# A change to a kernel

A Trainium2 kernel in raw Bass. Each change is traced through the code before it is run; then its result is given, and at the end why.

## The inputs

From the reference program:

~~~python
D_MODEL = 1024
BATCH = 1
SEQ = 128
DEPTH = 2
DEC_BATCH = 1
DEC_SEQ = 512
PAST_LEN = 128
GRID_W = 64
N_SSM_LAYERS = (DEPTH + 1) // 2
N_ATTN_LAYERS = DEPTH // 2
EPS = 1e-6
F_FLOOR = 1e-30
SSD_D_INNER = D_MODEL
SSD_HEAD_DIM = 64
SSD_HEADS = SSD_D_INNER // SSD_HEAD_DIM
SSD_GROUPS = 2
SSD_HPG = SSD_HEADS // SSD_GROUPS
SSD_STATE = 128
SSD_XBC = SSD_D_INNER + 2 * SSD_GROUPS * SSD_STATE
SSD_CONV = 3
SSD_CHUNK = 128
HG_D = D_MODEL
HG_HEAD_DIM = 128
HG_HEADS = HG_D // HG_HEAD_DIM
HG_CHUNK = 32
SSM_IN = SSD_D_INNER + SSD_XBC + 2 * SSD_HEADS + 5 * HG_D
ATTN_HEADS = 16
ATTN_KV_HEADS = 4
ATTN_GROUP = ATTN_HEADS // ATTN_KV_HEADS
ATTN_HEAD_DIM = D_MODEL // ATTN_HEADS
ATTN_IN = (ATTN_HEADS + 2 * ATTN_KV_HEADS) * ATTN_HEAD_DIM
ATTN_BLOCK = 128
ROPE_THETA = 10000.0
FFN_DIM = 2816
FFN_CONV = 3
kernel_name = 'hybrid_ssd_hgrn2_gqa_diffusion_step'
~~~

The reference program's inputs, by name, type and shape:

~~~text
x_prompt: float32 [1, 128, 1024]
x_sample: float32 [1, 512, 1024]
cache_k: float32 [1, 1, 4, 128, 64]
cache_v: float32 [1, 1, 4, 128, 64]
state_ssd: float32 [1, 1, 2, 16, 64, 128]
state_hgrn: float32 [1, 1, 2, 8, 128, 128]
c: float32 [1, 1024]
c_ctx: float32 [1024]
ada_w: float32 [2, 1024, 6144]
ada_b: float32 [2, 6144]
norm_g: float32 [2, 4, 1024]
ssm_w_in: float32 [1, 1024, 7712]
ssd_conv_w: float32 [1, 3, 1536]
ssd_conv_b: float32 [1, 1536]
ssd_dt_bias: float32 [1, 2, 16]
ssd_a_log: float32 [1, 2, 16]
ssd_d: float32 [1, 16]
ssd_norm_g: float32 [1, 1024]
hg_lb_logits: float32 [2, 1, 1024]
hg_norm_g: float32 [1, 1024]
ssm_w_out: float32 [1, 2048, 1024]
attn_w_qkv: float32 [1, 1024, 1536]
attn_q_norm: float32 [1, 64]
attn_k_norm: float32 [1, 64]
attn_w_out: float32 [1, 1024, 1024]
ffn_w_up: float32 [2, 1024, 5632]
ffn_conv_w: float32 [2, 3, 5632]
ffn_conv_b: float32 [2, 5632]
ffn_w_down: float32 [2, 2816, 1024]
~~~

## The kernel

This version passes the check below. Parts that the changes do not touch are left out, as marked.

~~~python
from contextlib import ExitStack
import numpy as np
import concourse.bass as bass
from concourse import mybir
F32 = mybir.dt.float32
F32R = mybir.dt.float32r
U8 = mybir.dt.uint8
ALU = mybir.AluOpType
ACT = mybir.ActivationFunctionType
AX_X = mybir.AxisListType.X
P = 128
D_MODEL = 1024
KT = D_MODEL // P
SAMPLE, PROMPT = 512, 128
NT = SAMPLE + PROMPT
HALF = NT // 2
SEQS = ((0, SAMPLE, 1), (SAMPLE, NT, 0))
# ... lines 18 to 24 left out
LEVELS = 7
# ... lines 26 to 34 left out
ADA_RING = 2
N_ADA = 2 * 6 * KT
ADA_W = 2 * D_MODEL
ADA_ROUNDS = N_ADA * P // ADA_W
ADA_BIG = KT - ADA_RING
CP = NT + 1
UP = NT + 3
_SMALL = [("cond", KT * 2), ("ada_b", N_ADA), ("norm_g", 2 * 4 * KT), ("sconv_w", 3 * 12), ("sconv_b", 12),
          ("fconv_w", 2 * 3 * 44), ("fconv_b", 2 * 44), ("ssd_g", KT), ("hg_g", KT), ("ssd_d", KT),
          ("lb", 2 * KT), ("q_g", 1), ("k_g", 1), ("dt_b", 32), ("a_log", 32)]
SMALL = {}
# ... lines 46 to 51 left out
def plan():
# ... lines 53 to 63 left out
    def ffn(layer):
        done = 0
        for p, ks in enumerate(FFN_PARTS):
            while done < min(ks.stop + 1, FFN_T):
                full("gate", (layer, done))
                full("val", (layer, done))
                done += 1
            part(f"ffn{layer}", p)
# ... lines 72 to 100 left out
TILES, N_SLOTS = plan()
LAST_TILE = {}
for _t, (_k, _i, _kts) in enumerate(TILES):
    for _s, _, _ in _kts:
        LAST_TILE[_s] = _t
MID_SLOTS = [_s for _s in range(N_SLOTS) if TILES[LAST_TILE[_s]][2][-1][0] != _s]
MID_COUNT = {_s: _n + 1 for _n, _s in enumerate(MID_SLOTS)}
FIRST_OF = {}
for _t, (_k, _i, _kts) in enumerate(TILES):
    FIRST_OF.setdefault(_k, _t)
    FIRST_OF.setdefault((_k, _i[0] if isinstance(_i, tuple) else _i), _t)
    FIRST_OF.setdefault((_k, _i), _t)
# ... lines 113 to 118 stand in the diff
    if s < S_LATE:
        return s - W_EARLY if s >= W_EARLY else None
    n = s - S_LATE
    x = W_LATE - W_EARLY
    return None if n < x else S_LATE - 1 if n == x else S_LATE - 2 if n == x + 1 else s - W_LATE
def prep_plan():
    at, now = {}, T_OG + KT - 2
    for s in range(S_LATE, N_SLOTS):
        before = slot_before(s)
# ... lines 128 to 158 left out
N_ADALN0, N_HG, N_SSD, N_QK = 0, 1, 9, 10
# ... lines 160 to 175 left out
def hybrid_step(nc, x, x_tok, cond_small, consts, masks8, rope, s_ssd, s_hg, cache_k, cache_v, wstream, wada,
                y_out, k_out, v_out, ssd_out, hg_out):
    yssd_dram = nc.dram_tensor("yssd_scratch", [P, KT * NT], F32).ap()
    with ExitStack() as ctx:
        def sb(name, shape, dt=F32, stack=ctx):
            return stack.enter_context(nc.sbuf_tensor(name, shape, dt))
        def sem(name):
            return ctx.enter_context(nc.semaphore(name))
# ... lines 184 to 191 left out
        hh = sb("hh", [P, KT, NT], F32R)
        with ExitStack() as ph:
            av = sb("av", [P, TT, KV_HEADS * HD], F32, ph)
        hl = sb("hl", [P, KT, NT], F32R)
        ybuf = sb("ybuf", [P, KT, NT])
        sq = sb("sq", [P, 2, NT + 2])
        rtb = sb("rtb", [P, 2 * NT])
        rt, rb = rtb[:, 0:NT], rtb[:, NT:2 * NT]
        ygs = rtb[:, 0:D_MODEL]
        with ExitStack() as ph:
            _ = sb("wk01", [P, 2, NT + 4], F32, ph)
            hg6 = sb("hg6", [P, 2, NT + 4], F32R, ph)
        wk = sb("wk", [P, 4, NT + 4])
        cm = sb("cm", [P, 8, P])
        m8 = sb("m8", [P, 2 * LEVELS * 64 + P], U8)
        small = sb("small", [P, N_SMALL])
        mod = sb("mod", [P, N_ADA, 2])
        condT = sb("condT", [P, KT, 32])
        scal = sb("scal", [P, 6, KT, 2])
# ... lines 211 to 215 left out
        wkf = flat(wk[:])
        junk = flat(sq[:])[:, 0:D_MODEL]
        gbc = adaring[:].rearrange("p (c n) -> p c n", c=2)
        def par(name, a=None, b=None):
            lo, hi = SMALL[name]
            return small[:, lo:hi] if a is None else small[:, lo + a:lo + (a + 1 if b is None else b)]
# ... lines 222 to 253 left out
        tps = [tp, flat(sq[:])[:, 0:2 * HG_SET * P].rearrange("p (d h t) -> p d h t", d=2, h=HG_SET)]
        qp = wk[:, 0:2, 0:HG_SET * P].rearrange("p d (h t) -> p d h t", h=HG_SET)
        ktok = wk[:, 2:4, 0:HG_SET * P].rearrange("p d (h t) -> p d h t", h=HG_SET)
        mask_in = ybuf[:, 0:2].rearrange("p f t -> p (f t)")[:, 0:2 * LEVELS * 64 + P]
        sfin, xw = sq[:, 0, 0:512], sq[:, 1, 0:512]
        heads4 = lambda a: a.rearrange("p d (h t) -> p d h t", h=4)
        egs = [eg, heads4(wk[:, 2:4, 0:512])]
        ecs = [ec, heads4(sq[:, :, 0:512])]
        xds = [[xd[:, 0], xd[:, 1]], [rt[:, 0:512], rb[:, 0:512]]]
        cbms = [[cbm[:, 0], cbm[:, 1]], [rt[:, 512:NT], rb[:, 512:NT]]]
        xk = sb("xk", [P, TT, D_MODEL])
        xT = flat(xk[:]).rearrange("p (f t) -> p f t", f=KT)
        with ExitStack() as ph:
            adabig = sb("adabig", [P, ADA_BIG, ADA_W], F32, ph)
# ... lines 268 to 279 left out
        def pr(p, par):
            i = 2 * (p % 4) + par
            return wk[:, i, 0:NT] if i < 4 else sq[:, i - 4, 0:NT] if i < 6 else (rt, rb)[i - 6]
# ... lines 283 to 304 left out
            return pg[:, 1, 512:1024] if d else ps[:, 3, :]
        def ada_slot(n):
            if n < ADA_BIG:
                return adabig[:, n]
            return adaring[:] if n % 2 == 0 else ybuf[:, 4:8].rearrange("p f t -> p (f t)")[:, 0:ADA_W]
        def ada_row_of(r):
            return rb[:, 0:512] if r else ybuf[:, 3, 0:512]
# ... lines 312 to 318 stand in the diff
        whi_ready = sem("whi_ready")
        wlo_ready = sem("wlo_ready")
        part_used = sem("part_used")
        tile_ready = sem("tile_ready")
        tile_free = [sem(f"tile_free{i}") for i in range(2)]
        cond_ready = sem("cond_ready")
        cond_zero = sem("cond_zero")
# ... lines 326 to 328 left out
        mod_ready = sem("mod_ready")
# ... lines 330 to 334 left out
        adabig_loaded = [sem(f"adabig_loaded{i}") for i in range(ADA_BIG)]
        rt_ready = sem("rt_ready")
        r_ready = sem("r_ready")
        t_ready = sem("t_ready")
        aff_ready = sem("aff_ready")
        h_ready = sem("h_ready")
# ... lines 341 to 434 left out
        def modulated(eng, i):
            eng.wait_ge(mod_ready, -(-i // (2 * KT)))
# ... lines 437 to 453 left out
        def key_swap(r):
            return 2 * (r // 2), slice(r % 2 * HALF, (r % 2 + 1) * HALF)
# ... lines 456 to 471 left out
        def diagonal_bank(d):
            return pg[:, 0, 0:512] if d else ps[:, 0, :]
        def mod_at(layer, part, ft, c):
            i = (layer * 6 + part) * KT + ft
            return mod[:, i, c:c + 1]
        @block.sync
# ... lines 478 to 485 stand in the diff
                    return
                if n >= KT:
                    sp.wait_ge(ada_step_done, n - ADA_RING + 1)
                if n == 2 * KT + 1:
                    sp.wait_ge(yssd_out, 32)
                sp.dma_start(ada_slot(n), wada[n]).then_inc(ada_loaded[n % ADA_RING], 16)
            def load_w(s):
                if s >= RING:
                    sp.wait_ge(wlo_ready, s - RING + 1)
# ... lines 495 to 502 stand in the diff
                load_w(s)
                for n in ada_steps(s - 2):
                    load_ada(n)
            for tt in range(TT):
                sp.wait_ge(x_ready, 3 * TT + tt + 1)
                sp.dma_start(y_out[:, tt], xk[:, tt]).then_inc(y_written, 16)
            sp.wait_ge(y_written, 16 * TT)
        @block.tensor
        def _(pe):
            def ada_step(n):
                r, k = divmod(n, KT)
                w = ada_slot(n)
                if n < ADA_BIG:
                    pe.wait_ge(adabig_loaded[n], 16)
                else:
                    pe.wait_ge(ada_loaded[n % ADA_RING], 16 * ((n - ADA_BIG) // ADA_RING + 1))
                if k == 0 and r:
                    if r == 1:
                        pe.wait_ge(rt_ready, 1)
                    if r >= 3:
                        pe.wait_ge(mod_ready, r - 1)
# ... lines 524 to 537 left out
            def gemm(t, h_base=None, steps=None):
                kind, _, kts = TILES[t]
                out = tile_of(t)
                first, end = steps or (0, len(kts))
                if t >= 2 and first == 0:
                    pe.wait_ge(tile_free[t % 2], t // 2)
                for n, (s, pos, k) in list(enumerate(kts))[first:end]:
                    if n == first:
                        pe.wait_ge(wlo_ready, s + 1)
                    if h_base is not None:
                        pe.wait_ge(h_ready, h_base + k + 1)
                    for m, (a, w) in enumerate(((hh, whi), (hl, whi), (hh, wlo))):
                        for half in range(2):
                            last = nc.tensor.matmul(out[:, half], w[:, s % 2, pos, :],
                                                    a[:, k, half * HALF:(half + 1) * HALF],
                                                    start=n == 0 and m == 0, stop=n == len(kts) - 1 and m == 2)
                if end < len(kts):
                    return
                last.then_inc(tile_ready, 1)
                for n in ada_steps(t):
                    ada_step(n)
                if t in ADA_TURNS:
                    ada_turn(ADA_TURNS[t])
            def norm(n, which=ONES):
# ... lines 562 to 566 left out
                for i in range(count):
                    if n in POOLED:
                        src = rt
                    else:
                        pe.wait_ge(sq_ready, NORM_BASE[n] + i + 1)
                        src = sq[:, (NORM_BASE[n] + i) % 2]
                    for half in range(2):
                        last = nc.tensor.matmul(pn[:, half], cm[:, which, :], src[:, half * HALF:(half + 1) * HALF],
# ... lines 575 to 582 left out
            def turn(n, t, src):
                pe.wait_ge(tile_free[t % 2], t // 2 + 1)
                if n:
                    pe.wait_ge(vt_done, n)
                bank = ps[:, 0:2].rearrange("p a b -> p (a b)")
                for tt in range(TT):
                    last = nc.tensor.transpose(bank[:, tt * P:(tt + 1) * P], src[:, tt * P:(tt + 1) * P],
                                               cm[:, IDENT, :])
                last.then_inc(vt_ready, 1)
            def ssd(g, z1):
# ... lines 593 to 595 left out
                tok = lambda t: slice(t * P, (t + 1) * P)
# ... lines 597 to 607 left out
                pe.wait_ge(mod_ready, 2)
                for n, (d, t) in enumerate(SSD_STATES):
# ... lines 610 to 617 left out
                    while a < b:
                        c = min(b, (a // KT + 1) * KT)
                        gemm(z1 + a // KT, steps=(a % KT, a % KT + c - a))
# ... lines 621 to 642 left out
                for n, (t, q) in enumerate(SSD_UNITS):
# ... lines 644 to 650 left out
                    for h in range(4):
                        o = ps[64 * (h % 2):64 * (h % 2) + 64, 3, (h // 2) * P:(h // 2 + 1) * P]
                        hp = slice((4 * q + h) * SSD_P, (4 * q + h + 1) * SSD_P)
# ... lines 654 to 661 left out
            def hgrn(g):
# ... lines 663 to 677 left out
                for p, pair in enumerate(HG_PAIRS):
                    np_ = g * len(HG_PAIRS) + p
                    tok = [slice(t * P, (t + 1) * P) for t in pair]
# ... lines 681 to 733 left out
            def up(t, a, b, need=0):
# ... lines 735 to 740 left out
                hi, lo = split_pair(s)
                half = a // HALF
                out = tile_of(t)[:, half, a - half * HALF:b - half * HALF]
                for k in range(KT):
                    for m, (h, w) in enumerate(((hh, hi), (hl, hi), (hh, lo))):
# ... lines 746 to 752 left out
            def operands(stage, k):
                if stage == "out":
                    if k < KT:
                        return (*hg_pair(k), hg_ready, k + 1)
                    return hh[:, k - KT], hl[:, k - KT], hs_ready2, k - KT + 1
                if stage == "aout":
                    return hh[:, k], hl[:, k], as_ready, k + 1
                gi = (FFN_T if stage == "ffn1" else 0) + k
                return gh[:, gi % G_RING], gl[:, gi % G_RING], g_ready, gi + 1
            def mat(t):
                _, (stage, p, tt), kts = TILES[t]
# ... lines 764 to 767 left out
                tok = slice(tt * P, (tt + 1) * P)
# ... lines 769 to 771 left out
                for i, ch in order:
                    s, _, k = kts[i]
# ... lines 774 to 777 left out
                    hi, lo = split_pair(s)
                    for m, (a, w) in enumerate(((a_hi, hi), (a_hi, lo), (a_lo, hi))):
# ... lines 780 to 790 left out
            def turned_over(n, tt):
# ... lines 792 to 796 left out
                for ft in range(KT):
                    last = nc.tensor.transpose(ps[:, 2 * (q % 2) + ft // 4, ft % 4 * P:(ft % 4 + 1) * P],
                                               yt[:, tt, ft * P:(ft + 1) * P], cm[:, IDENT, :])
                last.then_inc(tp_ready, 1)
            def gates(n):
# ... lines 802 to 806 left out
                for c in range(2):
                    for ft in range(KT):
                        last = nc.tensor.transpose(ps[:, 2 * c + ft // 4, ft % 4 * P:(ft % 4 + 1) * P],
                                                   scal[:, 1, ft, c:c + 1].broadcast_to([P, P]), cm[:, IDENT, :])
# ... lines 811 to 819 left out
            def stage(name):
                for t in STAGE_TILES[name]:
                    if TILES[t][0] == "mat":
                        mat(t)
                        if name == "out" and t == FIRST_OF["mat"] + TT:
                            norm(N_SSD)
                    elif TILES[t][1][1] == 0:
                        if TILES[t][0] == "gate":
# ... lines 828 to 834 stand in the diff
                ada_step(n)
# ... lines 836 to 845 stand in the diff
            pe.wait_ge(att_zero, 1)
            pe.wait_ge(yu_done, 2 * len(SSD_UNITS))
            for g in range(2):
                for i in range(16):
                    gemm(t)
                    if i == 13 and g:
                        pe.wait_ge(o_done[1], len(HG_PAIRS))
                    if i > 12:
                        turn(4 * g + i - 12, t - 1, wk[:, (i - 13) % 2])
                    t += 1
                turn(4 * g + 4, t - 1, wk[:, 1])
                pe.wait_ge(vt_done, 4 * g + 5)
                pe.wait_ge(mod_ready, 4 + 2 * g)
                hgrn(g)
            for h in range(KT):
                gemm(t)
# ... lines 862 to 896 left out
            for i in range(2):
                turn(9 + i, FIRST_OF["av"] + i, wk[:, 2 + i])
# ... lines 899 to 923 left out
            def att_turn(p, k):
# ... lines 925 to 928 left out
                _, by_act, by_dve = att_count(p, k)
# ... lines 930 to 937 left out
            def att_pv(p, late):
# ... lines 939 to 942 left out
                _, by_act, by_dve = att_count(p + 1)
# ... lines 944 to 975 left out
        def _(act):
            chain = [0]
            prepped = [0]
            def link(ins):
                chain[0] += 1
                ins.then_inc(ach, 1)
                act.wait_ge(ach, chain[0])
            def cast(s):
                act.wait_ge(w_loaded[s % RING], 16 * (s // RING + 1))
                before = slot_before(s)
                if before in MID_COUNT:
                    act.wait_ge(part_used, MID_COUNT[before])
                elif before is not None:
                    act.wait_ge(tile_ready, LAST_TILE[before] + 1)
                nc.scalar.copy(split_pair(s)[0], flat(ring[:, s % RING])).then_inc(whi_ready, 1)
            def prep(t):
                upto = min(TILES[t][2][-1][0] + 2, S_LATE)
                for s in range(prepped[0], upto):
                    cast(s)
                prepped[0] = max(prepped[0], upto)
            def preps(t):
                for s in PREP_AT.get(t, []):
                    cast(s)
            def squares(n, src, waits, width=D_MODEL, tiles=None):
                for i in tiles or range(NORMS[n]):
                    c = NORM_BASE[n] + i
                    waits(i)
                    if c >= 2:
                        m = max(m for m in range(len(NORMS)) if NORM_BASE[m] <= c - 2)
                        if m in POOLED:
                            act.wait_ge(ac_ready, ac_count(c - 1))
                        else:
                            act.wait_ge(nsum_ready, ns_count(m) + c - 1 - NORM_BASE[m])
                    nc.scalar.activation(sq[:, c % 2, 0:NT], src(i), ACT.Square,
                                         scale=float(width) ** -0.5).then_inc(sq_ready, 1)
            def root(n):
                act.wait_ge(nsum_ready, ns_count(n + 1))
# ... lines 1013 to 1030 stand in the diff
                    act.wait_ge(ada_turned, r)
                nc.scalar.copy(ada_row_of(r), ada_bank(r)).then_inc(ada_row, 1)
            def arrived(t):
                if t in ADA_TURNS:
                    ada_copy(ADA_TURNS[t])
                act.wait_ge(tile_ready, t + 1)
            def conv_in(t, n):
# ... lines 1038 to 1041 left out
                nc.scalar.copy(wk[:, n % 2, 1:HALF + 1], a)
                nc.scalar.copy(wk[:, n % 2, HALF + 1:SAMPLE + 1], b[:, 0:SAMPLE - HALF])
                nc.scalar.copy(wk[:, n % 2, SAMPLE + 2:UP - 1], b[:, SAMPLE - HALF:]).then_inc(tile_free[t % 2], 1)
            def evac(t, dst, func=ACT.Copy, scale=1.0):
                arrived(t)
                nc.scalar.activation(two(dst), tile_of(t), func, scale=scale).then_inc(tile_free[t % 2], 1)
# ... lines 1048 to 1054 left out
            def ssd(g, z1):
# ... lines 1056 to 1058 left out
                for i in range(4):
                    if i == 0:
                        act.wait_ge(conv_done, 6 * (g + 1))
                    last = nc.scalar.activation(ybuf[:, 4 * g + i], xsT[:, i], ACT.Copy,
                                                scale=par("ssd_d", 4 * g + i))
# ... lines 1064 to 1071 left out
                for i in range(1, 4):
                    evac(z1 + i - 1, zs[:, i], ACT.Silu)
                    if i < 3:
                        prep(z1 + i)
                def step_sizes(n, d):
# ... lines 1077 to 1079 left out
                    for h in range(4):
                        c = d * 16 + HPG * g + 4 * q + h
                        last = nc.scalar.activation(rah[:, d, h], cm[:, (LE, GE)[d], :], ACT.Copy,
                                                    scale=adth[:, t, c:c + 1].bitcast(F32))
# ... lines 1084 to 1134 left out
            def stats(n, tt):
# ... lines 1136 to 1140 left out
                nc.scalar.activation(ss[:, q, 1:2], ss[:, q, 0:1], ACT.Sqrt, bias=EPS,
                                     scale=1.0 / D_MODEL).then_inc(std_ready, 1)
            def stats_x(n, tt):
# ... lines 1144 to 1147 left out
                nc.scalar.activation(ss[:, q, 3:4], ss[:, q, 2:3], ACT.Sqrt, bias=EPS,
                                     scale=1.0 / D_MODEL).then_inc(std2_ready, 1)
            def modulate(n, tt, b):
                q = n * TT + tt
                layer, which = ((0, 1), (1, 0), (1, 1))[n]
# ... lines 1153 to 1156 left out
                for ft in range(4 * b, 4 * b + 4):
                    o = q % 2 * D_MODEL + ft * P
                    last = nc.scalar.activation(wkf[:, o:o + P],
                                                ps[:, 2 * (q % 2) + ft // 4, ft % 4 * P:(ft % 4 + 1) * P],
                                                ACT.Identity, scale=scal[:, 0, ft, c:c + 1],
                                                bias=mod_at(layer, 3 * which, ft, c))
# ... lines 1163 to 1171 left out
            def up_tile(t):
                kind, (layer, k), _ = TILES[t]
                n = 12 + layer * 2 * FFN_T + 2 * k + (kind == "val")
                conv_in(t, n)
                if kind == "gate":
                    act.wait_ge(conv_ready, n + 1)
                    gi = layer * FFN_T + k
                    if gi:
                        act.wait_ge(g_ready, gi)
                    nc.scalar.activation(sq[:, 0, 0:CP], wk[:, 2 + n % 2, 0:CP], ACT.Silu).then_inc(conv_done, 1)
            def stage(name):
                n = TURN[name]
                for t in STAGE_TILES[name]:
                    kind, i, _ = TILES[t]
# ... lines 1186 to 1189 left out
                    _, p, tt = i
# ... lines 1191 to 1206 left out
                    modulate(n, TT - 1, 0)
            def ssd_norm(i):
                if i < 4:
                    squares(N_SSD, lambda f: xT[:, f], lambda f: act.wait_ge(yssd_in, 16) if f == 0 else None,
                            tiles=[2 * i, 2 * i + 1])
                if i == TT + 1:
                    root(N_SSD)
# ... lines 1214 to 1234 stand in the diff
                    nc.scalar.activation(eal[:], par("a_log"), ACT.Exp)
                    link(nc.scalar.activation(dtw[:, 2], dtw[:, 1], ACT.Exp, scale=-1.0))
                    nc.scalar.activation(dtw[:, 1], dtw[:, 2], ACT.Ln, bias=1.0).then_inc(dt_log, 1)
                    t += 1
                for i in range(6):
                    prep(t)
                    if n == 6:
# ... lines 1242 to 1245 left out
                    a, b = conv_cols(wk[:, 2 + n % 2])
# ... lines 1247 to 1250 left out
                prep(t)
# ... lines 1252 to 1254 left out
                prep(t + 1)
                ssd(g, t + 1)
                t += 4
            for g in range(2):
# ... lines 1259 to 1261 left out
                for i in range(4):
                    prep(t)
# ... lines 1264 to 1267 left out
                for d in range(2):
                    for i in range(4):
                        prep(t)
                        arrived(t)
                        nc.scalar.activation(two(fg[:, d, i]), tile_of(t), ACT.Sigmoid)
                        nc.scalar.activation(two(kg[:, d, i]), tile_of(t), ACT.Sigmoid,
                                             scale=-1.0).then_inc(tile_free[t % 2], 1)
                        t += 1
                for i in range(4):
                    prep(t)
                    if i >= 2:
                        act.wait_ge(vt_ready, 4 * g + i)
                    evac(t, wk[:, i % 2, 0:NT])
# ... lines 1281 to 1288 left out
            for h in range(KT):
                prep(t)
                preps(t)
                squares(N_HG + h, lambda i, h=h: ybuf[:, h], lambda i: None, width=P)
                if h >= 2:
                    act.wait_ge(og_done, h - 1)
                evac(t, wk[:, h % 2, 0:NT], ACT.Silu)
# ... lines 1296 to 1302 left out
            act.wait_ge(mod_ready, ADA_ROUNDS)
# ... lines 1304 to 1306 left out
            for i in range(N_HEAD_TILES + 2):
                t = t0 + i
                preps(t)
                if i < N_HEAD_TILES:
                    dst = head_tile(i)
                    evac(t, dst)
                    squares(N_QK + i, lambda _, dst=dst: dst, lambda _, t=t: act.wait_ge(*nt(t)), width=HD)
                else:
                    evac(t, wk[:, 2 + i - N_HEAD_TILES, 0:NT])
                if 1 <= i <= N_HEAD_TILES:
                    root(N_QK + i - 1)
                if 4 <= i < 4 + 2 * K_TILES:
# ... lines 1319 to 1321 left out
                    link(nc.scalar.copy(ak[HD:P, k + 1, toks], ak[HD:P, k, toks]))
# ... lines 1323 to 1330 left out
            def att_exp(p, par):
# ... lines 1332 to 1336 left out
                nc.scalar.activation(pr(p, par)[:, 0:n], scores(p, par), ACT.Exp, scale=HD ** -0.5,
                                     bias=mxs[:, p % 4, 1, par:par + 1],
# ... lines 1339 to 1356 left out
            for f in range(KT):
                act.wait_ge(ao_done, NPAIR)
                nc.scalar.copy(hh[:, f], ybuf[:, f]).then_inc(asc_ready, 1)
# ... lines 1360 to 1362 left out
        def _(dve):
            chain = [0]
            prepped = [0]
            V = nc.vector
            def link(ins):
                chain[0] += 1
                ins.then_inc(vch, 1)
                dve.wait_ge(vch, chain[0])
            def rest(s):
                dve.wait_ge(whi_ready, s + 1)
                hi, lo = split_pair(s)
                V.tensor_tensor(lo, flat(ring[:, s % RING]), hi.bitcast(F32), ALU.subtract).then_inc(wlo_ready, 1)
            def prep(t):
                upto = min(TILES[t][2][-1][0] + 2, S_LATE)
                for s in range(prepped[0], upto):
                    rest(s)
                prepped[0] = max(prepped[0], upto)
            def preps(t):
                for s in PREP_AT.get(t, []):
                    rest(s)
            def ada_bias(r):
                dve.wait_ge(ada_turned, r + 1)
                lo, hi = 2 * KT * r, 2 * KT * (r + 1)
                b = par("ada_b", lo, hi).rearrange("p (j b) -> p j b", j=4).unsqueeze(3).broadcast_to([P, 4, 4, 2])
                V.tensor_tensor(mod[:, lo:hi].rearrange("p (j b) c -> p j b c", j=4),
                                ada_bank(r).rearrange("p (b j e) -> p j b e", b=4, j=4)[:, :, :, 0:2], b,
                                ALU.add).then_inc(mod_ready, 1)
            def recip(n):
                dve.wait_ge(rt_ready, n + 1)
                V.reciprocal(rb[:], rt[:]).then_inc(r_ready, 1)
                dve.wait_ge(r_ready, n + 1)
# ... lines 1394 to 1417 stand in the diff
                if n:
                    dve.wait_ge(gt_ready, 2 * n)
                i = (layer * 6 + 3 * which + 2) * KT
                gcol = (layer * 4 + 2 * which + 1) * KT
                g = par("norm_g", gcol, gcol + KT).unsqueeze(2).broadcast_to([P, KT, 2])
                V.tensor_tensor(scal[:, 1], mod[:, i:i + KT, :], g, ALU.mult).then_inc(gate_ready, 1)
                if n < 3:
                    layer, which = divmod(n + 1, 2)
                    i = (layer * 6 + 3 * which + 1) * KT
                    gcol = (layer * 4 + 2 * which) * KT
                    g = par("norm_g", gcol, gcol + KT).unsqueeze(2).broadcast_to([P, KT, 2])
                    V.scalar_tensor_tensor(out=scal[:, 0], in0=mod[:, i:i + KT, :], scalar=1.0, in1=g,
                                           op0=ALU.add, op1=ALU.mult)
            def add_half(t, tt, ch, first=False):
                y, out = yt[:, tt, ch * 512:(ch + 1) * 512], pg[:, t % 2, ch * 512:(ch + 1) * 512]
                return V.tensor_tensor(y, y, out, ALU.add)
            def new_x(n, tt):
                q = n * TT + tt
                dve.wait_ge(std_ready, q + 1)
                link(V.reciprocal(ss[:, q, 4:5], ss[:, q, 1:2]))
# ... lines 1438 to 1440 left out
                V.scalar_tensor_tensor(out=xk[:, tt], in0=ygs, scalar=ss[:, q, 4:5], in1=xk[:, tt],
                                       op0=ALU.mult, op1=ALU.add).then_inc(x_ready, 1)
            def normed(n, tt):
                q = n * TT + tt
                dve.wait_ge(std2_ready, q + 1)
                link(V.reciprocal(ss[:, q, 5:6], ss[:, q, 3:4]))
                V.tensor_scalar(yt[:, tt], xk[:, tt], ss[:, q, 5:6], None, ALU.mult).then_inc(xn_ready, 1)
            def affine_tok(n, tt):
                q = n * TT + tt
                layer, which = divmod(n + 1, 2)
                dve.wait_ge(tp_ready, q + 1)
                for ft in range(4, KT):
                    o = q % 2 * D_MODEL + ft * P
                    last = V.tensor_scalar(wkf[:, o:o + P], ps[:, 2 * (q % 2) + 1, (ft - 4) * P:(ft - 3) * P],
                                           scal[:, 0, ft, 0:1], mod_at(layer, 3 * which, ft, 0), ALU.mult, ALU.add)
                link(last)
            def split_tok(n, tt, b):
                q = n * TT + tt
                tok = slice(tt * P, (tt + 1) * P)
# ... lines 1460 to 1463 left out
                link(V.tensor_copy(hh[:, 4 * b:4 * b + 4, tok], tmp))
                V.tensor_tensor(hl[:, 4 * b:4 * b + 4, tok], tmp, hh[:, 4 * b:4 * b + 4, tok].bitcast(F32),
                                ALU.subtract).then_inc(ht_ready, 1)
            def mat_tile(t):
                _, (name, p, tt), _ = TILES[t]
# ... lines 1469 to 1472 left out
                if left:
# ... lines 1474 to 1479 left out
                    else:
                        V.tensor_tensor(yt[:, tt], yt[:, tt], out, ALU.add).then_inc(tile_free[t % 2], 1)
# ... lines 1482 to 1503 left out
                if tt == TT - 1 and soon:
                    rest(soon[0])
                if tt >= 2:
                    split_tok(n, tt - 2, 1)
                if tt == TT - 1:
                    new_x(n, tt)
                    split_tok(n, tt - 1, 0)
                    for s in soon[1:]:
                        rest(s)
# ... lines 1513 to 1517 left out
            def pads():
                for c in (0, SAMPLE + 1, UP - 1):
                    last = V.memset(wk[:, 0:2, c:c + 1], 0.0)
                link(last)
            def conv(t, n, w, b):
                dve.wait_ge(tile_free[t % 2], t // 2 + 1)
                u, c = wk[:, n % 2], wk[:, 2 + n % 2, 0:CP]
                link(V.tensor_scalar(c, u[:, 1:CP + 1], w[1], b, ALU.mult, ALU.add))
                link(V.scalar_tensor_tensor(out=c, in0=u[:, 0:CP], scalar=w[0], in1=c, op0=ALU.mult, op1=ALU.add))
                ins = V.scalar_tensor_tensor(out=c, in0=u[:, 2:CP + 2], scalar=w[2], in1=c, op0=ALU.mult, op1=ALU.add)
                ins.then_inc(conv_ready, 1)
            def per_head(a, n):
                return a.unsqueeze(2).broadcast_to([P, a.shape[1], n])
            def ssd(g, z1):
                ns = len(SSD_STATES)
                hs = lambda d: slice(d * 16 + HPG * g, d * 16 + HPG * (g + 1))
# ... lines 1534 to 1536 left out
                link(last)
                dve.wait_ge(tr_done, 7 * (g + 1))
                dve.wait_ge(s0_in, 16 * 2 * (g + 1))
                for i, (d, t) in enumerate(SSD_STATES):
                    n = g * ns + i
                    if i in (4, 7):
                        prep(z1 + (1 if i == 4 else 2))
# ... lines 1544 to 1556 left out
                    link(V.tensor_tensor(view(st[:, d, nxt]), view(st[:, d, t]),
                                         per_head(dect[:, 2 * d + 1, t], SSD_P), ALU.mult))
                    dve.wait_ge(ls_ready, n + 1)
                    V.tensor_tensor(st[:, d, nxt], st[:, d, nxt], ps[:, 3, :], ALU.add).then_inc(st_ready, 1)
# ... lines 1561 to 1570 left out
                def add_output(n):
# ... lines 1572 to 1574 left out
                    V.tensor_tensor(y, y, ps[:, 3, 0:2 * P].rearrange("p (f t) -> p f t", f=2),
                                    ALU.add).then_inc(yu_done, 1)
# ... lines 1577 to 1579 left out
                for i, (t, q) in enumerate(SSD_UNITS):
# ... lines 1581 to 1593 left out
                    for d in range(2):
                        dve.wait_ge(ex_ready, 2 * u + d + 1)
                        V.tensor_tensor(egs[u % 2][:, d], egs[u % 2][:, d],
                                        cbms[u // 2 % 2][d].unsqueeze(1).broadcast_to([P, 4, P]),
                                        ALU.mult).then_inc(g_done, 1)
                        dve.wait_ge(exc_ready, 2 * u + d + 1)
                        V.tensor_tensor(ecs[u % 2][:, d], ecs[u % 2][:, d],
                                        bcT[:, 1, t * P:(t + 1) * P].unsqueeze(1).broadcast_to([P, 4, P]),
# ... lines 1602 to 1611 left out
            def hgrn(g):
                def decays(p):
                    np_ = g * len(HG_PAIRS) + p
                    for d in range(2):
                        tok = slice(HG_PAIRS[p][d] * P, (HG_PAIRS[p][d] + 1) * P)
                        pairs = fg[:, d, :, tok].rearrange("p h (b t) -> p h b t", t=2)
                        last = V.tensor_tensor(tlevel(np_, d, 1), pairs[:, :, :, 0], pairs[:, :, :, 1], ALU.mult)
                    for i in range(1, LEVELS):
                        link(last)
# ... lines 1621 to 1623 left out
                def start(p):
                    np_ = g * len(HG_PAIRS) + p
                    for d in range(2):
                        tok = slice(HG_PAIRS[p][d] * P, (HG_PAIRS[p][d] + 1) * P)
# ... lines 1628 to 1631 left out
                        V.copy_predicated(att[:, d], m8[:, 2 * LEVELS * 64:].unsqueeze(1).broadcast_to([P, HG_SET, P]),
# ... lines 1633 to 1636 left out
                for p, pair in enumerate(HG_PAIRS):
                    np_ = g * len(HG_PAIRS) + p
                    tok = [slice(t * P, (t + 1) * P) for t in pair]
                    for i in range(LEVELS):
                        w = 1 << i
                        for d in range(2):
# ... lines 1643 to 1645 left out
                            mask = m8[:, mo:mo + 64].rearrange("p (b w) -> p b w", w=w).unsqueeze(1)
# ... lines 1647 to 1653 left out
                            V.tensor_tensor(q, q, decay.unsqueeze(3).broadcast_to([P, HG_SET, 64 // w, w]),
# ... lines 1655 to 1657 left out
                            V.copy_predicated(halves(att[:, d], w, 1 - d), mask.broadcast_to([P, HG_SET, 64 // w, w]),
# ... lines 1659 to 1662 left out
                    for d in range(2):
# ... lines 1664 to 1672 left out
                        V.tensor_tensor(o, o, ps[:, 2 - d, :].rearrange("p (h t) -> p h t", h=HG_SET),
                                        ALU.add).then_inc(o_done[d], 1)
                    if p < len(HG_PAIRS) - 1:
                        for d in range(2):
# ... lines 1677 to 1685 left out
                            for h in range(HG_SET):
                                last = V.scalar_tensor_tensor(out=hst[:, d, h], in0=hst[:, d, h],
                                                              scalar=tlevel(np_, d, LEVELS)[:, h], in1=src[:, h],
                                                              op0=ALU.mult, op1=ALU.add)
                            last.then_inc(hs_done, 1)
            def up_tile(t):
                kind, (layer, k), _ = TILES[t]
                val = kind == "val"
                n = 12 + layer * 2 * FFN_T + 2 * k + val
                feat = k + val * FFN_T
                conv(t, n, [par("fconv_w", (layer * 3 + tap) * 44 + feat) for tap in range(3)],
                     par("fconv_b", layer * 44 + feat))
                if not val:
                    return
                gi = layer * FFN_T + k
# ... lines 1701 to 1704 left out
                for lo, hi, c in SEQS:
                    o = 1 - c
                    last = V.tensor_tensor(sq[:, 1, lo:hi], wk[:, 2 + n % 2, lo + o:hi + o],
                                           sq[:, 0, lo + o:hi + o], ALU.mult)
                link(last)
                link(V.tensor_copy(gh[:, gi % G_RING], sq[:, 1, 0:NT]))
                V.tensor_tensor(gl[:, gi % G_RING], sq[:, 1, 0:NT], gh[:, gi % G_RING].bitcast(F32),
# ... lines 1712 to 1724 left out
            def ssd_norm(i):
                if i == TT + 1:
                    recip(N_SSD)
                    dve.wait_ge(tile_ready, FIRST_OF["mat"])
                for f in {TT + 1: (0, 1, 2), TT + 2: (3, 4, 5), TT + 3: (6, 7)}.get(i, ()):
                    V.scalar_tensor_tensor(out=xT[:, f], in0=xT[:, f], scalar=par("ssd_g", f), in1=rb,
                                           op0=ALU.mult, op1=ALU.mult).then_inc(ssn_ready, 1)
                for f in {TT + 2: (0, 1), TT + 3: (2, 3), TT + 4: (4, 5), TT + 5: (6, 7)}.get(i, ()):
# ... lines 1733 to 1755 stand in the diff
                    V.tensor_tensor(dtw[:, 0], raw[:, :, 0:32], par("dt_b").unsqueeze(1).broadcast_to([P, TT, 32]),
                                    ALU.add).then_inc(vt_done, 1)
                    dve.wait_ge(vt_done, 1)
                    V.scalar_tensor_tensor(out=dtw[:, 1], in0=dtw[:, 0], scalar=-1.0, in1=dtw[:, 0],
                                           op0=ALU.mult, op1=ALU.max).then_inc(dt_abs, 1)
                    dve.wait_ge(dt_log, 1)
                    link(V.scalar_tensor_tensor(out=dtt[:], in0=dtw[:, 0], scalar=0.0, in1=dtw[:, 1],
                                                op0=ALU.max, op1=ALU.add))
                    V.scalar_tensor_tensor(out=adt[:], in0=dtt[:], scalar=-1.0,
                                           in1=eal[:].unsqueeze(1).broadcast_to([P, TT, 32]),
                                           op0=ALU.mult, op1=ALU.mult).then_inc(dt_ready, 1)
                    dve.wait_ge(dt_ready, 1)
                    link(V.tensor_copy(adth[:], adt[:]))
# ... lines 1769 to 1772 left out
                for i in range(6):
                    prep(t)
# ... lines 1775 to 1780 left out
                prep(t)
                prep(t + 1)
                if g == 0:
                    ada_bias(1)
# ... lines 1785 to 1790 left out
            for g in range(2):
                for i in range(4):
                    prep(t)
                    t += 1
                for d in range(2):
                    for i in range(4):
                        prep(t)
                        dve.wait_ge(tile_free[t % 2], t // 2 + 1)
                        c = d * KT + g * HG_SET + i
                        link(V.tensor_scalar(fg[:, d, i], fg[:, d, i], lbt[:, 1, c:c + 1], lbt[:, 0, c:c + 1],
                                             ALU.mult, ALU.add))
# ... lines 1802 to 1804 left out
                        if t in ADA_TURNS:
                            ada_bias(ADA_TURNS[t])
                        t += 1
                for i in range(4):
                    prep(t)
                    t += 1
                dve.wait_ge(fk_ready, 8 * (g + 1))
                ada_bias(3 + 2 * g)
                dve.wait_ge(vt_ready, 4 * g + 5)
                hgrn(g)
            def hg_rest(h):
                dve.wait_ge(hgc_ready, h + 1)
                hi, lo = hg_pair(h)
                V.tensor_tensor(lo, ybuf[:, h], hi.bitcast(F32), ALU.subtract).then_inc(hg_ready, 1)
            mixers_done(dve)
            for h in range(KT):
                prep(t)
                preps(t)
                recip(N_HG + h)
# ... lines 1824 to 1826 left out
                link(V.tensor_tensor(ybuf[:, h], ybuf[:, h], rb, ALU.mult))
                V.scalar_tensor_tensor(out=ybuf[:, h], in0=ybuf[:, h], scalar=par("hg_g", h), in1=wk[:, h % 2, 0:NT],
# ... lines 1829 to 1835 left out
            def qk_finish(j):
# ... lines 1837 to 1839 left out
                recip(N_QK + j)
                V.scalar_tensor_tensor(out=buf, in0=buf, scalar=par("k_g" if j < K_TILES else "q_g"), in1=rb[:],
                                       op0=ALU.mult, op1=ALU.mult).then_inc(qk_norm, 1)
            def rope_apply(j):
# ... lines 1844 to 1847 left out
                V.tensor_tensor(wk[:, 0, 0:SAMPLE], ps[:, 1, :], cs[:, 1], ALU.mult)
                link(V.tensor_tensor(buf, buf, cs[:, 0], ALU.mult))
                V.tensor_tensor(buf, buf, wk[:, 0, 0:SAMPLE], ALU.add).then_inc(rope_done, 1)
# ... lines 1851 to 1857 left out
            def att_max(p):
# ... lines 1859 to 1861 left out
                link(last)
                V.tensor_scalar(mxs[:, p % 4, 1], mxs[:, p % 4, 0], -HD ** -0.5, None, ALU.mult).then_inc(mx_ready, 1)
            def att_prob(p):
                n = P if ATT_PAIRS[p][1] == PROMPT_TT else NT
                dve.wait_ge(pe_exp, 2 * (p + 1))
                link(V.reciprocal(mxs[:, p % 4, 3], mxs[:, p % 4, 2]))
# ... lines 1868 to 1891 left out
            for f in range(KT):
                dve.wait_ge(asc_ready, f + 1)
                V.tensor_tensor(hl[:, f], ybuf[:, f], hh[:, f].bitcast(F32), ALU.subtract).then_inc(as_ready, 1)
# ... lines 1895 to 1898 left out
        def _(pool):
            G = nc.gpsimd
            def add_squares(n):
                if n:
                    pool.wait_ge(r_ready, n)
                for i in range(NORMS[n]):
# ... lines 1905 to 1907 left out
                    if i == 0:
                        G.tensor_copy(rt[:], sq[:, c % 2, 0:NT]).then_inc(ac_ready, 1)
                    else:
                        pool.wait_ge(ac_ready, k)
                        G.tensor_tensor(rt[:], rt[:], sq[:, c % 2, 0:NT], ALU.add).then_inc(ac_ready, 1)
# ... lines 1913 to 1928 left out
            for g in range(SSD_GROUPS):
                if g:
                    pool.wait_ge(yu_done, len(SSD_UNITS))
                else:
                    pool.wait_ge(h_ready, KT)
# ... lines 1934 to 2000 left out
def qp_need(np_, i, d):
    base = np_ * (4 + 2 * LEVELS)
    return base + 4 if i == 0 else base + 4 + 2 * (i - 1) + d + 1
def constant_arrays():
# ... lines 2005 to 2013 left out
    m8 = []
# ... lines 2015 to 2023 left out
    m8 = np.concatenate(m8, axis=1).astype(np.float32)
# ... lines 2025 to 2037 left out
def kernel(**inputs):
# ... lines 2039 to 2041 left out
    cm, m8, rope = constant_arrays()
# ... lines 2043 to 2121 left out
~~~

## The check

Each version is built for the chip and then run in the instruction-level simulator with its race detector on. The run must end, and the outputs must be finite and agree with the reference within bounds. A version can fail by a data race, a semaphore race, a deadlock, NaN or inf, wrong values, a read of memory that it has not written, or a refusal by the build. The simulator fills memory that was never written with NaN and refuses most reads of bytes that still belong to an earlier tile. The race detector takes semaphore waits and drains, with what follows from them, as order. Queue order serves between TensorE's matmuls and transposes, except in the row-tile case below; on another engine it does not order a compute instruction's write after an earlier compute instruction's read, whatever the distance. It also counts as data races, when nothing orders them, two engines on one PSUM bank and 32-partition quadrant, reads included; two matmuls from different row tiles of one tiling mode into one bank and quadrant; and two Pool instructions in which different Q7 cores both read or both write the same 16 partitions, the cores being counted from each operand's start partition. A wait on an engine's compute instruction covers its earlier compute instructions. Most reads of SBUF or PSUM bytes last written under another tensor's name are refused, padding included.

## Change 1, to the kernel above

~~~diff
--- before.py
+++ after.py
@@ -113,6 +113,7 @@
 STAGE_TILES = {_g: [_t for _t, (_k, _i, _) in enumerate(TILES)
                     if (_k == "mat" and _i[0] == _g) or (_k in ("gate", "val") and f"ffn{_i[0]}" == _g)] for _g in PARTS}
 W_EARLY, W_LATE = 2, 5
+FIRST_LEAD = 3
 S_LATE = TILES[FIRST_OF["mat"]][2][0][0]
 T_OG = FIRST_OF["og"]
 def slot_before(s):
@@ -312,7 +313,8 @@
         def ada_bank(r):
             return ps[:, 2 + r % 2, :] if r else pg[:, 1, 512:1024]
         small_in = sem("small_in")
-        x_in = sem("x_in")
+        masks_in = sem("masks_in")
+        x_in = [sem(f"x_in{i}") for i in range(2)]
         x_again = sem("x_again")
         w_loaded = [sem(f"w_loaded{i}") for i in range(RING)]
         ada_loaded = [sem(f"ada_loaded{i}") for i in range(ADA_RING)]
@@ -478,8 +480,9 @@
         def _(sp):
             sp.dma_start(small[:], cond_small).then_inc(small_in, 16)
             sp.dma_start(cm[:], consts).then_inc(small_in, 16)
-            sp.dma_start(xT[:], x).then_inc(x_in, 16)
-            sp.dma_start(mask_in, masks8).then_inc(small_in, 16)
+            for half in range(2):
+                ft = slice(half * KT // 2, (half + 1) * KT // 2)
+                sp.dma_start(xT[:, ft], x[:, ft]).then_inc(x_in[half], 16)
             def load_ada(n):
                 if n < ADA_BIG:
                     sp.dma_start(ada_slot(n), wada[n]).then_inc(adabig_loaded[n], 16)
@@ -495,8 +498,10 @@
                 sp.dma_start(ring[:, s % RING], wstream[s]).then_inc(w_loaded[s % RING], 16)
             for n in range(KT):
                 load_ada(n)
+            sp.wait_ge(adabig_loaded[ADA_BIG - 1], 16)
             for s in range(RING - 1):
                 load_w(s)
+            sp.dma_start(mask_in, masks8).then_inc(masks_in, 16)
             for n in ada_steps(0):
                 load_ada(n)
             for s in range(RING - 1, N_SLOTS):
@@ -828,7 +833,7 @@
                             open_stage(t, TURN[name] - 1)
                     else:
                         both(t)
-            pe.wait_ge(small_in, 48)
+            pe.wait_ge(small_in, 32)
             norm(N_ADALN0)
             pe.wait_ge(cond_ready, 1)
             for n in range(KT):
@@ -836,10 +841,15 @@
             ada_turn(0)
             t = 0
             for g in range(SSD_GROUPS):
-                for _ in range(8 if g == 0 else 7):
-                    gemm(t, h_base=0 if t == 0 else None)
-                    if t == 1:
-                        turn(0, 0, sq[:, 0])
+                if g == 0:
+                    for k in range(KT + FIRST_LEAD):
+                        for t, n in ((0, k), (1, k - FIRST_LEAD)):
+                            if 0 <= n < KT:
+                                gemm(t, h_base=0, steps=(n, n + 1))
+                    turn(0, 0, sq[:, 0])
+                    t = 2
+                for _ in range(6 if g == 0 else 7):
+                    gemm(t)
                     t += 1
                 ssd(g, t)
                 t += 3
@@ -1013,18 +1023,13 @@
                 if n:
                     act.wait_ge(r_ready, n)
                 nc.scalar.activation(two(rt[:]), pn, ACT.Sqrt, bias=EPS).then_inc(rt_ready, 1)
-            def affine(k, layer, which, base):
-                modulated(act, (layer * 6 + 3 * which + 2) * KT)
-                for ft in range(KT):
-                    n = k * KT + ft
-                    act.wait_ge(t_ready, n + 1)
-                    if ft >= 2:
-                        act.wait_ge(h_ready, base + ft - 1)
-                    for lo, hi, c in SEQS:
-                        last = nc.scalar.activation(wk[:, 2 + ft % 2, lo:hi], wk[:, ft % 2, lo:hi], ACT.Identity,
-                                                    scale=scal[:, 0, ft, c:c + 1],
-                                                    bias=mod_at(layer, 3 * which, ft, c))
-                    last.then_inc(aff_ready, 1)
+            def affine(ft):
+                if ft >= 4:
+                    act.wait_ge(h_ready, ft - 3)
+                for lo, hi, c in SEQS:
+                    last = nc.scalar.activation(wk[:, ft % 4, lo:hi], xT[:, ft, lo:hi], ACT.Identity,
+                                                scale=scal[:, 0, ft, c:c + 1], bias=mod_at(0, 0, ft, c))
+                last.then_inc(aff_ready, 1)
             def ada_copy(r):
                 act.wait_ge(ada_step_done, KT * (r + 1))
                 if r:
@@ -1214,21 +1219,26 @@
                 for f in {TT + 1: (0, 1, 2), TT + 2: (3, 4, 5), TT + 3: (6, 7)}.get(i, ()):
                     act.wait_ge(ssn_ready, f + 1)
                     nc.scalar.copy(hh[:, f], xT[:, f]).then_inc(ssc_ready, 1)
-            act.wait_ge(small_in, 48)
+            act.wait_ge(small_in, 32)
             act.wait_ge(cond_zero, 1)
             nc.scalar.activation(condT[:, :, 0:2], par("cond").rearrange("p (k c) -> p k c", c=2),
                                  ACT.Silu).then_inc(cond_ready, 1)
             act.wait_ge(lb_d, 1)
             nc.scalar.activation(lbt[:, 1], lbt[:, 0], ACT.Exp).then_inc(lb_e, 1)
-            squares(N_ADALN0, lambda i: xT[:, i], lambda i: act.wait_ge(x_in, 16) if i == 0 else None)
+            squares(N_ADALN0, lambda i: xT[:, i], lambda i: act.wait_ge(x_in[2 * i // KT], 16))
             root(N_ADALN0)
             ada_copy(0)
-            prep(0)
-            affine(0, 0, 0, 0)
+            act.wait_ge(t_ready, KT + 1)
+            for ft in range(KT):
+                affine(ft)
+                if ft == 0:
+                    cast(0)
+                if ft == 2:
+                    cast(1)
+            prepped[0] = 2
             t = n = 0
             for g in range(SSD_GROUPS):
                 if g == 0:
-                    prep(t)
                     evac(t, sq[:, 0, 0:NT])
                     prep(t + 1)
                     act.wait_ge(dt_abs, 1)
@@ -1394,24 +1404,23 @@
             def split(dst, src, n):
                 link(V.tensor_copy(dst[0], src))
                 V.tensor_tensor(dst[1], src, dst[0].bitcast(F32), ALU.subtract).then_inc(h_ready, 1)
-            def adaln(k, layer, which, base, n):
-                modulated(dve, (layer * 6 + 3 * which + 2) * KT)
-                i = (layer * 6 + 3 * which + 1) * KT
-                gcol = (layer * 4 + 2 * which) * KT
-                g = par("norm_g", gcol, gcol + KT).unsqueeze(2).broadcast_to([P, KT, 2])
-                link(V.scalar_tensor_tensor(out=scal[:, 0], in0=mod[:, i:i + KT, :], scalar=1.0, in1=g,
-                                            op0=ALU.add, op1=ALU.mult))
-                if n != N_ADALN0:
-                    recip(n)
-                for ft in range(KT + 1):
-                    if ft < KT:
-                        if ft >= 2:
-                            dve.wait_ge(aff_ready, k * KT + ft - 1)
-                        V.tensor_tensor(wk[:, ft % 2, 0:NT], xT[:, ft], rb[:], ALU.mult).then_inc(t_ready, 1)
-                    if ft:
-                        f = ft - 1
-                        dve.wait_ge(aff_ready, k * KT + f + 1)
-                        split((hh[:, f], hl[:, f]), wk[:, 2 + f % 2, 0:NT], base + f)
+            def adaln():
+                recip(N_ADALN0)
+                for ft in range(KT):
+                    V.tensor_tensor(xT[:, ft], xT[:, ft], rb[:], ALU.mult).then_inc(t_ready, 1)
+                ada_bias(0)
+                dve.wait_ge(mod_ready, 1)
+                g = par("norm_g", 0, KT).unsqueeze(2).broadcast_to([P, KT, 2])
+                V.scalar_tensor_tensor(out=scal[:, 0], in0=mod[:, KT:2 * KT, :], scalar=1.0, in1=g,
+                                       op0=ALU.add, op1=ALU.mult).then_inc(t_ready, 1)
+                for ft in range(KT):
+                    dve.wait_ge(aff_ready, ft + 1)
+                    split((hh[:, ft], hl[:, ft]), wk[:, ft % 4, 0:NT], ft)
+                    if ft == 0:
+                        rest(0)
+                    if ft == 2:
+                        rest(1)
+                prepped[0] = 2
             def gates(n):
                 layer, which = divmod(n, 2)
                 dve.wait_ge(mod_ready, ADA_ROUNDS)
@@ -1733,23 +1742,21 @@
                     dve.wait_ge(ssc_ready, f + 1)
                     V.tensor_tensor(hl[:, f], xT[:, f], hh[:, f].bitcast(F32), ALU.subtract).then_inc(hs_ready2, 1)
             V.memset(condT[:], 0.0).then_inc(cond_zero, 1)
-            dve.wait_ge(small_in, 48)
-            link(V.tensor_copy(m8[:], mask_in))
+            dve.wait_ge(small_in, 32)
             V.tensor_tensor(lbt[:, 0], par("lb"), par("lb"), ALU.subtract).then_inc(lb_d, 1)
             dve.wait_ge(lb_e, 1)
             link(V.reciprocal(lbt[:, 2], lbt[:, 1]))
             link(V.tensor_tensor(lbt[:, 3], lbt[:, 1], lbt[:, 2], ALU.mult))
             link(V.tensor_tensor(lbt[:, 0], lbt[:, 3], lbt[:, 3], ALU.subtract))
             link(V.tensor_scalar(lbt[:, 1], lbt[:, 0], -1.0, 1.0, ALU.mult, ALU.add))
-            recip(N_ADALN0)
-            ada_bias(0)
-            prep(0)
-            adaln(0, 0, 0, 0, N_ADALN0)
+            adaln()
+            dve.wait_ge(h_ready, KT)
             pads()
+            dve.wait_ge(masks_in, 16)
+            link(V.tensor_copy(m8[:], mask_in))
             t = n = 0
             for g in range(SSD_GROUPS):
                 if g == 0:
-                    prep(t)
                     prep(t + 1)
                     dve.wait_ge(vt_ready, 1)
                     raw = ps[:, 0:2].rearrange("p a b -> p (a b)")[:, 0:NT].rearrange("p (t n) -> p t n", t=TT)
~~~

### Trace

1. Hunks, in order.
- `FIRST_LEAD = 3`: new constant.
- Semaphores: `masks_in` is new; `x_in` becomes a list of two.
- SP start: x goes into `xT` in two halves; the mask DMA leaves the head of the queue and `small_in`.
- SP later: a wait on `adabig_loaded[ADA_BIG - 1]` before the weight loads; the mask DMA into `mask_in` (`ybuf[:, 0:2]`) after them.
- PE: `small_in` 32; tiles 0 and 1 are interleaved by k step.
- ACT `affine(ft)`: four `wk` slots, source `xT`, one `t_ready` threshold.
- ACT main: `x_in` per half, `cast(0)` and `cast(1)` placed between affines, `prepped[0] = 2`.
- DVE `adaln()`: in-place scaling of `xT`, then `ada_bias(0)`, `scal`, the splits, `rest(0)` and `rest(1)`.
- DVE main: the `m8` copy moves after `pads()`; `dve.wait_ge(h_ready, KT)` is added.

2. `small_in`. Two DMAs remain, each +16, total 32, and the shown waits on PE, ACT and DVE are all 32. The Trainium skill on DMA says two DMAs sharing a semaphore make an intermediate count ambiguous; 32 is the full sum, so both have landed. A wait in an omitted Pool line cannot be seen.

3. x halves. half 0 gives `slice(0, 4)`, half 1 gives `slice(4, 8)`. `xT` is `xk` viewed as [128, 8, 640] (5 × 1024 = 5120 = 8 × 640). `squares` waits `x_in[2 * i // KT]`: i=0 gives 0, i=3 gives 6//8=0, i=4 gives 1, i=7 gives 14//8=1. Each DMA has its own semaphore, and each tile is read after its half lands.

4. Mask DMA. Size: 2·7·64+128 = 1024 words, within words 0 to 1023 of `ybuf`. Does it meet `ada_row_of(0)` at `ybuf[:, 3]` (from word 1920) or the odd ada slot at `ybuf[:, 4:8]` (from word 2560)? No overlap. Its queue position follows `load_ada(0..7)` (n < KT, no step wait), `adabig_loaded[5]` ≥ 16 (its own DMA) and `load_w(0..RING-2)` (no wait, s < RING). Nothing in front of it depends on DVE, so `dve.wait_ge(masks_in, 16)` is met.
Who next writes `ybuf[:, 0:2]`? ACT's `nc.scalar.activation(ybuf[:, 4 * g + i]...` after `conv_done` 6. The convolutions run on DVE after `link(V.tensor_copy(m8[:], mask_in))`, whose wait holds DVE until the copy is complete. The line incrementing `conv_done` there is left out, but six convolutions need `conv_ready` from that later DVE code. The shown uses of `m8` are in DVE `hgrn`, later still.

5. DVE `adaln`. `recip` waits `rt_ready` 1, writes `rb` and waits `r_ready` 1. Eight multiplies then overwrite `xT` in place. Can they race with ACT's squares, which read `xT`? `rt_ready` comes from ACT's `root`, issued after the squares; a wait on an engine's compute instruction covers its earlier compute instructions. The DMAs are ordered through ACT's `x_in` waits.
`ada_bias(0)` waits `ada_turned` 1 and writes `mod[:, 0:16]`; `mod_ready` 1 is waited before `mod[:, KT:2 * KT, :]` is read. Index check against the removed form with layer=which=0: i = KT, gcol = 0. Equal.
`t_ready` totals 8 + 1 = 9; ACT waits `KT + 1` = 9. That covers `xT`, `scal[:, 0]` and, through DVE's `mod_ready` wait, the shift `mod_at(0, 0, ft, c)`, index ft < 8. So dropping `modulated` loses no order.

6. Does overwriting `xT` lose x for a later reader? The later visible uses are `ssd_norm`, which reads it after `yssd_in`, and `xk` as token-major x, for which `x_tok` and `x_again` exist. The loading line is left out. The h_ready=KT condition that Pool uses still follows every read of `xT`, since each `aff_ready` is waited before its split.

7. The ACT/DVE ring over `wk`. ft=0: affine writes `wk[:, 0]`, `aff_ready` 1; DVE splits, `h_ready` 1. ft=4: ACT waits `h_ready` 1, the split that read `wk[:, 0]`. ft=7: waits `h_ready` 4, the split of ft=3 from `wk[:, 3]`. The increment sits on the second reader and the first is `link`ed, so both reads are covered.
Deadlock? ACT order: affine0, cast0, affine1, affine2, cast1, affine3, affine4 (needs split0). DVE order: split0, rest0 (needs cast0), split1, split2, rest1 (needs cast1), split3. cast0 needs only `w_loaded[0]`; cast1 only `w_loaded[1]`. Every wait points backwards.

8. Weight bookkeeping. `prep(0)` reached `TILES[0][2][-1][0] + 2`; it is 2 if tile 0 ends in slot 0, which the plan's omitted lines fix. `gemm` waits `wlo_ready` only at its first step, so each such tile sits in one slot, and the `s >= W_EARLY` rule with two early slots fits slot = tile. `prepped[0] = 2` then makes the removed second `prep(t)` an empty one. `prep(1)` casts slot 2, with before=0, waiting `tile_ready` 1: tile 0 is finished. `whi_ready` and `wlo_ready` still rise in slot order.

9. PE interleave. k=0..2: tile 0 only. k=3: tile 0 step 3, tile 1 step 0. k=7: tile 0 step 7 ends (`end` = 8), `tile_ready` 1, then `ada_steps(0)`. k=8..10: tile 1 steps 5 to 7, `tile_ready` 2. `turn(0, 0, sq[:, 0])` follows, t=2, and six gemms end at t=8, as eight did before.
Start flags use the absolute n from `list(enumerate(kts))[first:end]`, so `start` is true only at n=0, m=0. Does an open group of tile 1 lose its bits? The PSUM page says `first_mm` clears the bank it writes. `add_half` puts tiles at `pg[:, t % 2]`; `tile_of` is left out, but its halves need separate banks even in the old code, and alternate tiles are double-buffered by `tile_free[t % 2]`. Ada round 1 uses `ps[:, 3]`, from `ada_bank`, a different bank.
`ada_bank(0)` is `pg[:, 1, 512:1024]`, read by DVE in `ada_bias(0)`. Could tile 1, now started earlier, hit it? Its first step waits `h_ready` 1, incremented by DVE after `mod_ready` 1 was waited. Closed.

10. PE waits. Tile 0 step 0 needs `wlo_ready` 1 (rest0) and `h_ready` 1. Tile 0 step 3 needs `h_ready` 4; tile 1 step 0 needs `wlo_ready` 2, from rest1 after split2. DVE waits on nothing of PE's in that stretch. Ada step 8 needs `ada_loaded[0]` ≥ 32; SP's `load_ada(8)` waits `ada_step_done` 7, already met by round 0. No cycle.

11. After the loop. `dve.wait_ge(h_ready, KT)` stands before `pads()`, which overwrites columns 0 and 513 of `wk[:, 0:2]` last read by splits on the same engine; queue order would not serve, and the wait does. ACT's `evac(0, sq[:, 0, 0:NT])` waits `tile_ready` 1; its old readers on PE are covered by the `nsum_ready` wait in `root`. ACT's later `conv_in` writes into `wk` follow `tile_ready` 1, which PE raised after `h_ready` 8. A later `ada_copy(1)` writes `rb` on ACT after `t_ready` 9, hence after the multiplies that read it.

12. Arithmetic is unchanged: (x·rb)·scale + shift in fp32, then the hi/lo split. The operands are SBUF tensors of unchanged kinds and no buffer is added; only semaphores are.

13. Weighing. No fault is found. The riskiest new access is tile 1's earlier start in `pg[:, 1]` beside the DVE read of `ada_bank(0)`, closed by `pe.wait_ge(h_ready, h_base + k + 1)`; next is the four-slot `wk` reuse, closed by `act.wait_ge(h_ready, ft - 3)`. Residual risk lies in omitted lines that might use `small_in`, `t_ready` or the old `xT`. The forecast is a pass.

Verdict before the run: it passes the check (chance of passing: 88 in 100).

### Result

The version passed the check. It also gave the right result on a Trainium2 chip.

## Why change 1 passed

A near version failed with a semaphore race:

~~~text
SemaphoreRace: Activation (I-15586) waits for semaphore $102 x_in >= 16, which can be met by SP (I-54) (incremented it to 16) and also by SP (I-55) (incremented it to 32): on hardware the wait may pass after either.
~~~

From that version to this one:

~~~diff
--- before.py
+++ after.py
@@ -315,5 +315,5 @@
         small_in = sem("small_in")
         masks_in = sem("masks_in")
-        x_in = sem("x_in")
+        x_in = [sem(f"x_in{i}") for i in range(2)]
         x_again = sem("x_again")
         w_loaded = [sem(f"w_loaded{i}") for i in range(RING)]
@@ -483,5 +483,5 @@
             for half in range(2):
                 ft = slice(half * KT // 2, (half + 1) * KT // 2)
-                sp.dma_start(xT[:, ft], x[:, ft]).then_inc(x_in, 16)
+                sp.dma_start(xT[:, ft], x[:, ft]).then_inc(x_in[half], 16)
             def load_ada(n):
                 if n < ADA_BIG:
@@ -1226,5 +1226,5 @@
             act.wait_ge(lb_d, 1)
             nc.scalar.activation(lbt[:, 1], lbt[:, 0], ACT.Exp).then_inc(lb_e, 1)
-            squares(N_ADALN0, lambda i: xT[:, i], lambda i: act.wait_ge(x_in, 32 if i >= KT // 2 else 16))
+            squares(N_ADALN0, lambda i: xT[:, i], lambda i: act.wait_ge(x_in[2 * i // KT], 16))
             root(N_ADALN0)
             ada_copy(0)
~~~

The place that the near version broke is the input, now loaded by two DMAs in flight together. `sp.dma_start(xT[:, ft], x[:, ft]).then_inc(x_in[half], 16)` gives each half its own semaphore, and `act.wait_ge(x_in[2 * i // KT], 16)` makes features 0 to 3 wait on `x_in[0]` and 4 to 7 on `x_in[1]`. Each wait is for the full count of one DMA, so only that DMA can meet it.

The near version used one `x_in` and waited for 16 in the first half, 32 in the second. Its message names the pair: the `>= 16` wait can be met by I-54 or by I-55. The Trainium skill's DMA page gives the chip's reason: the 16 engines of a DMA finish independently, so part of the second DMA can fill the count while the first has not landed, and ACT squares stale bytes. The wait for 32 is the full sum of both and is sound, as is `small_in` at 32.

The other risks close too: `act.wait_ge(h_ready, ft - 3)` protects the four `wk` slots, `KT + 1` on `t_ready` covers the eight scaled features and `scal`, and `masks_in` guards the later mask copy.

The trace in hindsight. The forecast was right. Step 3 decided it: it found that each half has its own semaphore and recounted the indices at features 0, 3, 4 and 7; step 2 had already given the rule that an intermediate count over two DMAs, here unordered, is ambiguous. Step 13 ranked the early start of tile 1 in `pg[:, 1]` first, and left the `x_in` pair out of its ranking, while the near run shows that pair to be a real hazard. Steps 2, 6, 8 and 9 rested partly on left-out lines (Pool waits, the token-major load, the slot plan, `tile_of`); the passing run settles those doubts for the simulator, and the correct chip result is reported separately.

To carry over. When one load is split into DMAs that are in flight together and consumed part by part, check that each partial wait has a semaphore that only its own DMA increments; a shared one is sound only when waited to the full sum, or when each increment that the wait does not count is ordered after the wait or after the increments that it counts.
